# A change to a kernel

A Trainium2 kernel in raw Bass. Each change is traced through the code before it is run; then its result is given, and at the end why.

## The inputs

From the reference program:

~~~python
D_MODEL = 2048
BATCH = 1
SEQ = 256
DEPTH = 1
CTX_LEN = 256
GRID_W = 64
A_HEADS = 8
A_DK = 128
A_DV = 128
A_WIDTH = A_HEADS * A_DK
B_WIDTH = 1024
CONV_W = 3
D_FF = 5632
CHUNK = 64
EPS = 1e-6
REC_COLS = 4 * A_WIDTH
IN_COLS = REC_COLS + A_WIDTH + 3 * B_WIDTH + 2 * D_MODEL
N_META = 16
BLOCK_Q = 128
SB_HEADS = 8
SB_HEAD_DIM = 128
SB_WIDTH = SB_HEADS * SB_HEAD_DIM
DIFF_HEADS = 8
DIFF_QK_DIM = 64
DIFF_V_DIM = 2 * DIFF_QK_DIM
DIFF_QK_WIDTH = DIFF_HEADS * 2 * DIFF_QK_DIM
DIFF_WIDTH = DIFF_HEADS * DIFF_V_DIM
MIX_WIDTH = SB_WIDTH + DIFF_WIDTH
IN_SIZES = (SB_WIDTH, SB_WIDTH, SB_WIDTH, SB_WIDTH,
            DIFF_QK_WIDTH, DIFF_QK_WIDTH, DIFF_WIDTH, DIFF_WIDTH)
IN_WIDTH = 4 * SB_WIDTH + 2 * DIFF_QK_WIDTH + 2 * DIFF_WIDTH
ROPE_THETA = 500000.0
ROT_DIM = DIFF_QK_DIM // 4
RMS_EPS = 1e-6
SUBLN_EPS = 1e-5
_drawn_inputs = setup_inputs
def setup_inputs(seed=0):
    out = dict(first_inputs(seed))
    for name, value in second_inputs(seed + 1).items():
        if name != "x":
            out[name + "_2"] = value
    return out
def setup_inputs(seed=0):
    import zlib
    import numpy as np
    out = dict(_drawn_inputs(seed))
    spreads = {}
    factors = {'ctx': 8.0,
     'c_ctx': 8.0,
     'norm1_g': 6.082,
     'lb_raw': 8.0,
     'a_norm_g': 8.0,
     'norm2_g': 8.0,
     'ffn_db': 8.0,
     'norm_w_2': 3.953,
     'q_norm_w_2': 8.0,
     'k_norm_w_2': 7.693,
     'lambda_q1_2': 4.045,
     'lambda_k1_2': 2.941,
     'subln_w_2': 8.0}
    for name, (base, spread) in spreads.items():
        noise = np.random.default_rng([zlib.crc32(name.encode()), seed]).standard_normal(out[name].shape)
        drawn = base * np.exp(spread * noise) if base else spread * noise
        out[name] = __import__('jax').numpy.asarray(drawn.astype(out[name].dtype))
    for name, factor in factors.items():
        out[name] = (out[name] * factor).astype(out[name].dtype)
    return out
~~~

## The kernel

This version passes the check below. Parts that the changes do not touch are left out, as marked.

~~~python
from contextlib import ExitStack
import numpy as np
import concourse.bass as bass
from concourse import mybir
F32 = mybir.dt.float32
F32R = mybir.dt.float32r
U32 = mybir.dt.uint32
ACT = mybir.ActivationFunctionType
ALU = mybir.AluOpType
AX = mybir.AxisListType
P = 128
D = 2048
KD = D // P
T = 256
HEADS = 8
FF = 5632 // P
NMETA = 16
# ... lines 18 to 27 left out
PHASES = [
# ... lines 29 to 36 left out
    ("down", 8, "ssssssss"),
# ... lines 38 to 67 left out
SBW = sum(w for _, _, w in SBQ)
# ... lines 69 to 102 left out
def build(nc, xct, metat, crow, vec, con1, con2, wts, wdown, park, outt):
    ctx = ExitStack()
    with ctx:
        base = 8320
        def at(name, kb, shape, dt=F32):
            return nc.alloc_sbuf_tensor_at(name, shape, dt, offset=base + int(kb * 1024))
        def sem(name):
            return ctx.enter_context(nc.semaphore(name))
# ... lines 111 to 113 left out
        HX = at("hx", 66.1875, [P, 4, KD, T], F32R)
# ... lines 115 to 129 left out
        MRG = at("mrg", 150.1875, [P, 2, KD, T], F32R)
# ... lines 131 to 215 left out
        OD = at("od", b0 + 12.25, [P, T])
# ... lines 217 to 221 left out
        ACC = ctx.enter_context(nc.psum_tensor("acc", [P, 4, 512], F32))
# ... lines 223 to 269 left out
        def vcd(name, j):
            return VEC[:, bass.ds(VCOLS[name][0] + j, 1)]
# ... lines 272 to 288 left out
        def halves(ph):
            return ((0, DH), (DH, DT)) if ph == "down" else ((0, 8), (8, 16))
        def row_bank(i):
            return (AUX, ACC)[i % 2][:, 3, :]
        block = ctx.enter_context(nc.Block())
        @block.sync
        def _(sp):
            def fetch(ph, i, p):
                u, u4 = unit(ph, i, p)
                if ph == "down":
                    src = wdown[bass.ds(u - UNIT0[ph], 1)].rearrange("a p t n -> (a p) t n")
                    sp.dma_start(RAW[:, p % 4, 0:DT, :], src).then_inc(raw_full[p % 4], 16)
                else:
                    w = u if UNIT0[ph] < UNIT0["down"] else u - 64
                    src = wts[bass.ds(w, 1)].rearrange("a p t n -> (a p) t n")
# ... lines 304 to 356 left out
            with sp.Fori(0, ITERS["down"]) as i:
                for p in range(8):
                    load("down", i, p)
# ... lines 360 to 370 left out
        def _(pool):
# ... lines 372 to 386 left out
            pool.wait_ge(mm_half, 2 * PROD0["down"])
# ... lines 388 to 393 left out
        def _(act):
# ... lines 395 to 398 left out
            def hi(ph, i, p, only=(0, 1)):
# ... lines 400 to 404 left out
                for h in only:
                    a, b = (halves(ph) if p < L else ((0, 8), (8, 16)))[h]
                    need = 2 if ph == "down" and p == L else h + 1
# ... lines 408 to 461 left out
            def rec_gate(i, d):
                done("rec", i, 2 * d)
                act.wait_ge(bank_free, prod_index("rec", i, 2 * d) - 3)
                A.activation(SG[:, d].rearrange("p s t -> p (s t)"), ACC[:, d, :], ACT.Sigmoid).then_inc(gate_sig, 1)
# ... lines 466 to 468 left out
            def rec_query(i):
                done("rec", i, 6)
                act.wait_ge(bank_free, prod_index("rec", i, 0))
                A.activation(SGQ[:], ACC[:, 3, 0:T], ACT.Sigmoid).then_inc(gate_sig, 1)
            def rec_state(i):
                act.wait_ge(s_mm, 1 + i + 1)
                A.activation(ST[:, :, bass.ds(i, 1), :].rearrange("p s a d -> p s (a d)"),
# ... lines 476 to 514 left out
            def mix_yb_high(i):
                x = lambda d: YAB[:, d, bass.ds(i, 1), 0:T].rearrange("p a t -> p (a t)")
# ... lines 517 to 523 left out
            def mix_ya_high(i):
                x = lambda d: YAB[:, d, bass.ds(i, 1), 0:T].rearrange("p a t -> p (a t)")
                act.wait_ge(ya_made, i + 1)
                A.activation(x(0), YT[:], ACT.Copy).then_inc(ya_high, 1)
            def mix_head(i, peeled):
                f = FG[:, :, bass.ds(i, 1), :].rearrange("p d a t -> p d (a t)")
                qf = QF[:, bass.ds(i, 1), :].rearrange("p a t -> p (a t)")
# ... lines 531 to 553 left out
                A.activation(GS[:], ACC[:, 0, 0:T], ACT.Silu).then_inc(bank_free, 1)
# ... lines 555 to 559 left out
                A.activation(SCB[:], ACC[:, 1, 0:T], ACT.Copy).then_inc(bank_free, 1)
# ... lines 561 to 569 left out
            def merge_columns(i, peeled=False):
                ph = "merge0" if peeled else "merge"
                for jj in range(4):
# ... lines 573 to 582 left out
                    A.activation(GA[:], ACC[:, b % 4, 0:T], ACT.Sigmoid).then_inc(gate_sig, 1)
                    hi(ph, i, p2)
                    done(ph, i, p1)
                    A.activation(GB[:], ACC[:, (b + 1) % 4, 0:T], ACT.Sigmoid).then_inc(gate_sig, 1)
# ... lines 587 to 594 left out
            def out_squares(i, last=False):
                for jj in range(4):
# ... lines 597 to 601 left out
                    A.activation(SQ2[:, jj % 2, :], X1[:, bass.ds(4 * i + jj, 1), :].rearrange("p a t -> p (a t)"),
# ... lines 603 to 619 left out
            def up_columns(i, peeled=False):
                for jj in range(2):
                    first = peeled and jj == 0
# ... lines 623 to 628 left out
                    A.activation(AT[:, 1:5, 1:GRID + 1], ACC[:, 2 * jj, 0:T].rearrange("p (r c) -> p r c", c=GRID), ACT.Copy)
                    A.activation(CV[:], ACC[:, 2 * jj, 0:T], ACT.Identity, scale=vcd("dw", 4 * FF + j),
                                 bias=vcd("db", j)).then_inc(a_copied, 1)
                    hi("up", i, 2 * jj + 2, (1,) if first else (0, 1))
                    if first:
# ... lines 634 to 640 left out
            def down_columns(i, last=False):
# ... lines 642 to 644 left out
                for jj in range(2):
# ... lines 646 to 650 left out
                    for q in range(4):
                        hi("down", i, 4 * jj + q + 1)
                        if tail and q == 1:
                            done("down", i, 4)
                            high(0, 10)
                        if tail and q == 2:
                            done("down", i, 5)
# ... lines 658 to 660 left out
                    act.wait_ge(bank_free, prod_index("down", i, 4 * jj + 3) + 1)
                    act.wait_ge(s3_added, 1 + 2 * i + jj)
                    x = XF[:, bass.ds(2 * i + jj, 1), :].rearrange("p a t -> p (a t)")
# ... lines 664 to 666 left out
            with act.Fori(0, ITERS["down"] - 1) as i:
                down_columns(i)
            down_columns(ITERS["down"] - 1, True)
# ... lines 670 to 731 left out
        def _(pe):
            for one in (kd_tr, v_tr, s_mm, o_mm, ss2_mm, ss3_mm, d_sc, dv_tr, d_av, b_z, bv_tr, b_av):
                pe.sem_inc(one, 1)
            def mm(*a, **k):
                return pe.matmul(*a, **k)
            def prod(ph, i, p, xh, xl, out, groups=None, bank_wait=None, between=None,
# ... lines 738 to 744 left out
                for h, (a, b) in enumerate(halves(ph)):
# ... lines 746 to 748 left out
                    for k in range(a, b):
# ... lines 750 to 753 left out
                        first, last = groups(k) if groups else (k == 0, k == n - 1)
                        o = out(k)
                        mm(o, HI[:, slot, k, 0:P], xh(k), start=first, stop=False)
                        mm(o, HI[:, slot, k, 0:P], xl(k), start=False, stop=False)
                        ins = mm(o, LO[:, slot, k, 0:P], xh(k), start=False, stop=last)
                    ins.then_inc(mm_half, 1)
            def rows(i, p):
                u, u4 = unit("mod1", i, p)
                pe.wait_ge(raw_full[p], 16 * (u4 + 1))
                for k in range(KD):
                    j = 32 * (k % 4)
                    ins = mm(row_bank(i)[j:j + 32, p * P:(p + 1) * P], CS32[:, k, :], RAW[:, p, k, :], start=k < 4,
                             stop=k >= KD - 4, tile_position=(0, j))
                ins.then_inc(mm_half, 2)
            def turns(i):
# ... lines 769 to 771 left out
                for p in range(4):
                    ins = mm(AUX[:, 1 + i % 2, 2 * p:2 * p + 2], ROW[:, i % 2, p * P:(p + 1) * P], vc("sel", 0, 2), start=True, stop=True)
                ins.then_inc(col_mm, 1)
            pe.wait_ge(c_silu, 1)
            xch, xcl = (lambda k: HX[:, 0:3:2, k, 0:T]), (lambda k: HX[:, 1:4:2, k, 0:T])
# ... lines 777 to 780 left out
            def early_step(s, k, high, low):
                if k % 8 == 0:
                    pe.wait_ge(lo_half, 2 * s + k // 8 + 1)
                o = ACC[:, s, :].rearrange("p (s t) -> p s t", s=2)
                mm(o, high, xch(k), start=k == 0, stop=False)
                mm(o, high, xcl(k), start=False, stop=False)
                ins = mm(o, low, xch(k), start=False, stop=k == KD - 1)
# ... lines 788 to 795 left out
            for i in range(ITERS["mod1"]):
                for p in range(4):
# ... lines 798 to 800 left out
                    if i == 0 and p == 3:
                        pe.wait_ge(sq1_read, 4)
                        mm(AUX[:, 0, :], ONESR[:], SS1[:].rearrange("p s t -> p (s t)"), start=True, stop=True).then_inc(ss1_mm, 1)
# ... lines 804 to 825 left out
            def rec_state(i):
# ... lines 827 to 829 left out
                for d in range(2):
                    for t in range(2):
                        ins = mm(AUX[:, 2, d * P:(d + 1) * P], KDT[:, 2 * d + t, :], VCT[:, t, :], start=t == 0, stop=t == 1)
                ins.then_inc(s_mm, 1)
            def rec_query(ph, i, p, between=None):
                prod(ph, i, p, lambda k: HX[:, 0, k, 0:T], lambda k: HX[:, 1, k, 0:T], lambda k: ACC[:, 3, 0:T],
# ... lines 836 to 839 left out
            def rec_head(i, second=False):
                for p in range(3):
                    prod("rec", i, 2 * p, xch, xcl, lambda k: ACC[:, p, :].rearrange("p (s t) -> p s t", s=2),
# ... lines 843 to 853 left out
            def mix_level(i, l):
# ... lines 855 to 857 left out
                for t in range(2):
                    far = t if l < LEVELS - 1 else 1 - t
                    ins = mm(AUX[:, l % 2, t * P:(t + 1) * P], k[:, t * P:(t + 1) * P], q[:, far * P:(far + 1) * P],
                             start=True, stop=True)
                ins.then_inc(tile_mm, 1)
            def mix_same(i):
                pe.wait_ge(ks_ready, i + 1)
                pe.wait_ge(ya_ready, i)
                for t in range(2):
                    ins = mm(AUX[:, 2, t * P:(t + 1) * P], KS[:, t * P:(t + 1) * P], QK[:, 0, t * P:(t + 1) * P], start=True, stop=True)
                ins.then_inc(tile_mm, 1)
            def mix_outputs(i):
                pe.wait_ge(tile_read, 9 * i + 9)
                pe.wait_ge(qs_ready, i + 1)
                pe.wait_ge(on_ready, i)
                for t in range(2):
                    o = AUX[:, 3, t * P:(t + 1) * P]
                    for s in range(2):
                        mm(o, SC[:, s, t * P:(t + 1) * P], VT[:, s, bass.ds(i * P, P)], start=s == 0, stop=False)
                    for d in range(2):
                        ins = mm(o, QS[:, d, t * P:(t + 1) * P], ST[:, d, bass.ds(i, 1), :].rearrange("p a d -> p (a d)"),
                                 start=False, stop=d == 1)
                ins.then_inc(o_mm, 1)
            def mix_turn(i, last=False):
                pe.wait_ge(on_ready, i + 1)
                if not last:
                    pe.wait_ge(tile_read, 9 * i + 10)
                for t in range(2):
                    ins = pe.transpose(AUX[:, 2, T + t * P:T + (t + 1) * P], ON[:, t, :], c1("ident"))
                ins.then_inc(on_tr, 1)
            def mix_head(i, peeled):
                xh, xl = (lambda k: HX[:, 0, k, 0:T]), (lambda k: HX[:, 1, k, 0:T])
                prod("mix", i, 0, xh, xl, lambda k: ACC[:, 0, 0:T], between=None if peeled else lambda: mix_level(i - 1, 7))
                if peeled:
                    pe.wait_ge(s_ready, 1 + HEADS)
                else:
                    mix_outputs(i - 1)
                mix_same(i)
                mix_level(i, 0)
                prod("mix", i, 1, xh, xl, lambda k: ACC[:, 1, 0:T], between=lambda: mix_level(i, 1))
                if not peeled:
                    mix_turn(i - 1)
                mix_level(i, 2)
                prod("mix", i, 2, xh, xl, lambda k: ACC[:, 2, 0:T], between=lambda: mix_level(i, 3))
                mix_level(i, 4)
                prod("mix", i, 3, xh, xl, lambda k: ACC[:, 3, 0:T], between=lambda: mix_level(i, 5))
                mix_level(i, 6)
            mix_head(0, True)
            with pe.Fori(1, ITERS["mix"]) as i:
                mix_head(i, False)
            def merge_columns(i, peeled=False):
                xh, xl = (lambda k: HX[:, 0, k, 0:T]), (lambda k: HX[:, 1, k, 0:T])
                ph = "merge0" if peeled else "merge"
                for jj in range(4):
                    p, p1, p2, _ = merge_places(jj, peeled)
                    b = 3 * jj
                    first = peeled and jj == 0
                    prod(ph, i, p, xh, xl, lambda k: ACC[:, b % 4, 0:T],
                         between=(lambda: mix_level(HEADS - 1, 7)) if first else None,
                         lo_at=used(ph, i, p) - 2 if peeled and jj == 1 else None)
                    if first:
                        mix_outputs(HEADS - 1)
                    prod(ph, i, p1, xh, xl, lambda k: ACC[:, (b + 1) % 4, 0:T])
                    if first:
                        mix_turn(HEADS - 1, True)
                        pe.wait_ge(yb_ready, 1 + HEADS)
                    prod(ph, i, p2, lambda k: YAB[:, 2 - 2 * (k // 8), k % 8, 0:T], lambda k: YAB[:, 3 - 2 * (k // 8), k % 8, 0:T],
                         lambda k: ACC[:, (b + 2) % 4, (1 - k // 8) * T:(2 - k // 8) * T], lambda k: (k % 8 == 0, k % 8 == 7),
                         between=(lambda: pe.wait_ge(ya_ready, 1 + HEADS)) if first else None)
            merge_columns(0, True)
            with pe.Fori(1, ITERS["merge"]) as i:
                merge_columns(i)
            def out_columns(i, peeled=False):
                for jj in range(4):
                    prod("out", i, 2 * jj, lambda k: MRG[:, 0, k, 0:T], lambda k: MRG[:, 1, k, 0:T], lambda k: ACC[:, jj, 0:T],
                         inputs=mrg_ready if peeled and jj == 0 else None, each=4,
                         lo_at=used("out", i, 2 * jj) - 2 if peeled and jj == 1 else None)
            out_columns(0, True)
            with pe.Fori(1, ITERS["out"]) as i:
                out_columns(i)
# ... lines 938 to 945 stand in the diff
            pe.wait_ge(sq2_done, 1 + KD)
            mm(AUX[:, 0, 0:T], ONESR[:], SQ2[:, 1, :], start=False, stop=True).then_inc(ss2_mm, 1)
            spare_products(SPARE[0])
            def up_step(p, k):
                slot = prod_index("up", 0, p) % 2
                if k % 8 == 0:
                    pe.wait_ge(lo_half, used("up", 0, p) + k // 8 + 1)
                o = ACC[:, p, 0:T]
                mm(o, HI[:, slot, k, 0:P], HXU[:, 0, k, 0:T], start=k == 0, stop=False)
                mm(o, HI[:, slot, k, 0:P], HXU[:, 1, k, 0:T], start=False, stop=False)
                return mm(o, LO[:, slot, k, 0:P], HXU[:, 0, k, 0:T], start=False, stop=k == KD - 1)
            pe.wait_ge(bank_free, prod_index("up", 0, 1) - 3)
            for n in range(KD + BEHIND):
                if n < KD:
                    if n in NORM2:
                        if 0 < NORM2.index(n) < len(SPARE):
                            spare_products(SPARE[NORM2.index(n)])
                        pe.wait_ge(hx2_ready, NORM2.index(n) + 1)
                    ins = up_step(0, n)
                    if n % 8 == 7:
                        ins.then_inc(mm_half, 1)
                if n >= BEHIND:
                    ins = up_step(1, n - BEHIND)
            ins.then_inc(mm_half, 2)
            def up_units(i, places):
                for p in places:
                    prod("up", i, p, lambda k: HXU[:, 0, k, 0:T], lambda k: HXU[:, 1, k, 0:T], lambda k: ACC[:, p, 0:T])
            up_units(0, (2, 3))
            with pe.Fori(1, ITERS["up"]) as i:
                up_units(i, range(4))
            with pe.Fori(0, ITERS["down"]) as i:
                for jj in range(2):
                    for q in range(4):
                        p = 4 * jj + q
                        u = prod_index("down", i, p)
                        if jj == 0:
                            pe.wait_ge(s_hidden, 1 + DT * (q + 1))
                        prod("down", i, p, lambda k: SH[:, DT * q + k, 0:T], lambda k: SL[:, DT * q + k, 0:T],
                             lambda k: ACC[:, jj, 0:T], lambda k: (q == 0 and k == 0, q == 3 and k == DT - 1),
                             bank_wait=u - 4 if q == 0 else False)
            def last_squares():
                pe.wait_ge(sqm_sum, 1)
                mm(AUX[:, 2, 0:NMETA], ONESR[:], SQMS[:], start=True, stop=True)
                pe.wait_ge(s3_added, 1 + KD)
                for m in range(2):
                    mm(AUX[:, m, 0:T], ONESR[:], S3[:, m, :], start=True, stop=False)
                pe.wait_ge(sq3_done, 1 + KD)
                pe.wait_ge(sq3f_done, 1 + KD)
                for m in range(2):
                    ins = mm(AUX[:, m, 0:T], ONESR[:], SQ3[:, 1, m, :], start=False, stop=True)
                ins.then_inc(ss3_mm, 1)
            def attn_head(i, peeled):
                def proj(p, meta, between=None, inputs=None, needs=None, bank_wait=None):
                    a = 0 if meta else NMETA
                    prod("attn", i, p, lambda k: U2[:, 0, k, a:TA], lambda k: U2[:, 1, k, a:TA],
                         lambda k: ACC[:, p % 4, 0:TA - a], between=between, inputs=inputs, needs=needs,
                         bank_wait=bank_wait)
                def tokens_major(src, bank):
                    for n, (a, w) in enumerate(((0, P), (P, P), (2 * P, NMETA))):
                        ins = pe.transpose(AUX[0:w, bank, n * P:(n + 1) * P], src[:, a:a + w], c1("ident"))
                    return ins
                if peeled:
                    proj(0, False, between=last_squares, inputs=u2_ready, needs={k: k + 1 for k in range(KD)},
                         bank_wait=PROD0["attn"] - 4)
                    pe.wait_ge(met_ready, 2)
                else:
                    proj(0, False)
                proj(1, True)
                proj(2, True)
                if peeled:
                    pe.wait_ge(lam_prod, 1)
                    pe.wait_ge(at_const, 1)
                    mm(AUX[:, 3, 0:2], ONEP[:], SMALL[:, 14:16], start=True, stop=True).then_inc(lam_mm, 1)
                    pe.wait_ge(in_con2, 16)
                    pe.wait_ge(rs3_done, 1)
                    pe.wait_ge(rs4_done, 1)
                pe.wait_ge(d_sq, i + 1)
                pe.wait_ge(mix_ready, 1 + 2 * i)
                mm(AUX[:, 0, 0:TA], c2("blk64"), DR[:, 0, :], start=True, stop=True)
                mm(AUX[:, 1, 0:TA], c2("blk64"), DR[:, 1, :], start=True, stop=True).then_inc(d_ms, 1)
# ... lines 1026 to 1030 left out
                for c in range(2):
                    r = slice(64 * c, 64 * c + 64)
                    mm(AUX[:, c, 0:P + NMETA], DQK[r, 0, NMETA:NMETA + P], DQK[r, 1, 0:P + NMETA], start=True, stop=True)
                    ins = mm(AUX[:, c, P + NMETA:P + NMETA + TA], DQK[r, 0, NMETA + P:TA], DQK[r, 1, :], start=True, stop=True)
# ... lines 1035 to 1037 left out
                for key, (a, q, w) in enumerate(SBQ):
                    ins = mm(AUX[:, 1, a:a + w], SKF[:, key * P:(key + 1) * P], SQF[:, q:q + w], start=True, stop=True)
# ... lines 1040 to 1053 left out
                mm(AUX[:, 0, 0:T], DVT[:, 0, :], WTS[:, NMETA + P:NMETA + P + T], start=True, stop=False)
                mm(AUX[:, 0, T - P - NMETA:T], DVT[:, 1, :], WTS[:, 0:NMETA + P], start=False, stop=False)
                mm(AUX[:, 0, T - NMETA:T], DVT[:, 2, :], WTS[:, SBW - NMETA:SBW], start=False, stop=True).then_inc(d_av, 1)
# ... lines 1057 to 1061 left out
                mm(AUX[:, 1, 0:SBW], c2("tri"), LZ[:], start=True, stop=False)
                mm(AUX[:, 1, q:T], ONEP[:], LZ[:, a1:a1 + w], start=False, stop=False)
                mm(AUX[:, 1, q:q + 2 * w].rearrange("p (a b) -> p a b", b=w)[:, :, w - NMETA:w], ONEP[:],
# ... lines 1065 to 1067 left out
                mm(AUX[:, 2, 0:T], ON128[:], OD[:], start=True, stop=True).then_inc(d_oms, 1)
                proj(7, False)
                pe.wait_ge(b_a, i + 1)
                mm(AUX[:, 3, 0:T], SVT[:, 0, :], AZ[:, 0:T], start=True, stop=False)
                mm(AUX[:, 3, q:T], SVT[:, 1, :], AZ[:, a1:a1 + w], start=False, stop=False)
                mm(AUX[:, 3, T - NMETA:T], SVT[:, 2, :], AZ[:, a2:a2 + NMETA], start=False, stop=True).then_inc(b_av, 1)
# ... lines 1074 to 1077 left out
            with pe.Fori(0, ITERS["proj"]) as i:
                for p in range(4):
                    prod("proj", i, p, lambda k: MIX[:, 0, k, 0:T], lambda k: MIX[:, 1, k, 0:T], lambda k: ACC[:, p, 0:T],
                         inputs=mix_ready, needs=head_order if p == 0 else {KD: 0})
        @block.vector
        def _(dve):
# ... lines 1084 to 1100 left out
            def mod_unit(ph, i, p, col, row):
                dve.wait_ge(raw_full[p % 4], 16 * (unit(ph, i, p)[1] + 1))
                w = RAW[:, p % 4].rearrange("p k n -> p (k n)")
                V.scalar_tensor_tensor(w, w, 1.0, row[:], ALU.mult, ALU.mult,
                                       accum_out=MODV[:, bass.ds(col, 1), 0:1].rearrange("p a b -> p (a b)")
# ... lines 1106 to 1142 left out
            def inputs(j):
                dve.wait_ge(h1_aff, j + 1)
                hh, hl = HX[:, 0:3:2, j, 0:T], HX[:, 1:4:2, j, 0:T]
# ... lines 1146 to 1183 left out
            def rec_head(i, peeled):
                def head(t, d):
                    return t[:, d, bass.ds(i, 1), :].rearrange("p a t -> p (a t)")
                def gate(d):
                    dve.wait_ge(gate_sig, 3 * i + d + 1)
                    l0 = LBV[:, 0, bass.ds(HEADS * d + i, 1)]
                    l1 = LBV[:, 1, bass.ds(HEADS * d + i, 1)]
# ... lines 1191 to 1220 left out
                V.tensor_copy(VS[:].rearrange("p s t -> p (s t)"), ACC[:, 2, :]).then_inc(bank_free, 1)
# ... lines 1222 to 1230 left out
                V.tensor_copy(VT[:, :, bass.ds(i * P, P)], AUX[:, 1, 0:T].rearrange("p (t d) -> p t d", t=2)).then_inc(vt_ready, 1)
# ... lines 1232 to 1234 left out
                V.tensor_tensor(QF[:, bass.ds(i, 1), :].rearrange("p a t -> p (a t)"), ACC[:, 3, 0:T], SGQ[:],
# ... lines 1236 to 1256 left out
            def mix_ya(i):
                x = lambda d: YAB[:, d, bass.ds(i, 1), 0:T].rearrange("p a t -> p (a t)")
                dve.wait_ge(on_tr, i + 1)
                V.scalar_tensor_tensor(YT[:], AUX[:, 2, T:2 * T], vc("anorm"), GS[:], ALU.mult, ALU.mult).then_inc(ya_made, 1)
            def mix_ya_low(i):
                x = lambda d: YAB[:, d, bass.ds(i, 1), 0:T].rearrange("p a t -> p (a t)")
                dve.wait_ge(ya_high, i + 1)
                V.tensor_tensor(x(1), YT[:], x(0).bitcast(F32), ALU.subtract).then_inc(ya_ready, 1)
            def mix_yb_low(i):
                x = lambda d: YAB[:, d, bass.ds(i, 1), 0:T].rearrange("p a t -> p (a t)")
# ... lines 1267 to 1281 left out
            def mix_head(i, peeled):
                def level(l):
# ... lines 1284 to 1286 left out
                    ar, qk = (bass.AP(t[:].tensor, 2 * T, [[4 * T, P]] + both) for t in (AR, QK))
                    q, row = (QLB, 2 * T) if l % 3 == 2 else (QLA, 4 * T)
                    q = bass.AP(q[:].tensor, l % 3 % 2 * 2 * T, [[row, P], [2 * h, blocks], [h, 2], [1, h]])
# ... lines 1290 to 1301 left out
                    if l < LEVELS - 1:
                        even, odd = (bass.AP(this[:].tensor, o, [[row, P], [2, 3 * blocks // 2]]) for o in (0, 1))
                        mark(V.tensor_tensor(bass.AP(after[:].tensor, 0, [[3 * (P, T)[l % 2], P], [1, 3 * blocks // 2]]), even, odd, ALU.mult))
                    tt = bass.AP(this[:].tensor, blocks + 1, [[row, P], [2, blocks], [-(blocks + 1), 2], [0, h]])
                    mark(V.tensor_tensor(ar, ar, tt, ALU.mult))
                qf = QF[:, bass.ds(i, 1), :].rearrange("p a t -> p (a t)")
# ... lines 1308 to 1332 left out
                V.tensor_tensor(UP[:, 1:T + 1], ACC[:, 2, 0:T], SCB[:], ALU.mult).then_inc(bank_free, 1)
# ... lines 1334 to 1347 left out
                V.tensor_tensor(SCB[:], ACC[:, 3, 0:T], SGG[:], ALU.mult).then_inc(bank_free, 1)
# ... lines 1349 to 1356 left out
            def merge_columns(i, peeled=False):
                ph = "merge0" if peeled else "merge"
                for jj in range(4):
                    p, p1, p2, after = merge_places(jj, peeled)
                    b, j = 3 * jj, 4 * i + jj
                    first = peeled and jj == 0
                    extra = lambda m: mod_unit(ph, i, m, 2 * KD + KINDS[ph][:m].count("m") - (jj if m < p2 else jj + 1), CROWB)
                    if first:
# ... lines 1365 to 1369 left out
                    if first:
# ... lines 1371 to 1375 left out
                    if first:
                        dve.wait_ge(in_crowb, 16)
                    if first:
# ... lines 1379 to 1382 left out
                    if not first:
# ... lines 1384 to 1386 left out
                    V.tensor_tensor(M1[:], ACC[:, (b + 2) % 4, 0:T], GA[:], ALU.mult).then_inc(bank_free, 1)
                    V.tensor_tensor(M2[:], ACC[:, (b + 2) % 4, T:2 * T], GB[:], ALU.mult).then_inc(bank_free, 1)
# ... lines 1389 to 1391 left out
                    o = lambda s: MRG[:, s, bass.ds(j, 1), 0:T].rearrange("p a t -> p (a t)")
# ... lines 1393 to 1405 left out
            def out_columns(i, peeled=False):
                for jj in range(4):
                    j = 4 * i + jj
                    first = peeled and jj == 0
                    if first:
                        lo("out", i, 2 * jj + 2)
                    mod_unit("out", i, 2 * jj + 1, 5 * KD + j, CROWB)
                    if not first:
# ... lines 1414 to 1418 left out
                    x1 = X1[:, bass.ds(j, 1), :].rearrange("p a t -> p (a t)")
                    g1 = MODV[:, bass.ds(32 + j, 1), 0:1].rearrange("p a b -> p (a b)")
                    V.scalar_tensor_tensor(x1, ACC[:, jj, 0:T], g1, x1, ALU.mult, ALU.add).then_inc(bank_free, 1)
# ... lines 1422 to 1453 left out
            def up_columns(i, peeled=False, last=False):
                for jj in range(2):
                    j = 2 * i + jj
                    first = peeled and jj == 0
# ... lines 1458 to 1467 left out
                    for n, rc in enumerate(taps[1:], 1):
                        a, w = tap(*rc)
                        if n == 4:
                            lo("up", i, 2 * jj + 2, (1,) if first else (0,))
                        if peeled and n == 6:
                            if first:
# ... lines 1474 to 1485 left out
                    if last and jj == 1:
                        lo("down", 0, 1)
                    dve.wait_ge(cv_sig, 1 + j + 1)
                    done("up", i, 2 * jj + 1)
                    V.tensor_tensor(CV2[:], ACC[:, 2 * jj + 1, 0:T], S1[:], ALU.mult).then_inc(bank_free, 1)
                    dve.wait_ge(bank_free, prod_index("up", i, 2 * jj + 1) + 1)
                    o = lambda t: t[:, bass.ds(j, 1), 0:T].rearrange("p a t -> p (a t)")
# ... lines 1493 to 1501 left out
            def down_columns(i, first=False, last=False):
                def low(a, b):
# ... lines 1504 to 1507 left out
                for jj in range(2):
                    j = 2 * i + jj
                    tail = last and jj == 1
                    for q in range(4):
                        if tail and q == 2:
                            done("down", i, 5)
                            low(0, 3)
                        if tail and q == 3:
                            done("down", i, 6)
                            low(3, 6)
                            lo("down", i, 8, (0,))
                            low(6, 8)
                            lo("down", i, 8, (1,))
                            low(8, 12)
                        elif not (first and jj == 0 and q == 0):
                            lo("down", i, 4 * jj + q + 1)
# ... lines 1524 to 1533 left out
                    done("down", i, 4 * jj + 3)
                    dve.wait_ge(in_x1b, 16)
                    xf = XF[:, bass.ds(j, 1), :].rearrange("p a t -> p (a t)")
                    g2 = MODV[:, bass.ds(80 + j, 1), 0:1].rearrange("p a b -> p (a b)")
                    V.scalar_tensor_tensor(xf, ACC[:, jj, 0:T], g2, xf, ALU.mult, ALU.add).then_inc(bank_free, 4)
                    if tail:
                        low(12, 15)
                    dve.wait_ge(bank_free, prod_index("down", i, 4 * jj + 3) + 1)
                    dve.wait_ge(s3_added, 1 + 2 * i + jj)
                    V.scalar_tensor_tensor(SQ3[:, jj, 1, :], xf, AM1[:, bass.ds(j, 1), 1:2].rearrange("p a b -> p (a b)"), xf,
                                           ALU.mult, ALU.mult).then_inc(sq3f_done, 1)
                    if tail:
                        low(15, 16)
            down_columns(0, first=True)
            with dve.Fori(1, ITERS["down"] - 1) as i:
                down_columns(i)
            down_columns(ITERS["down"] - 1, last=True)
# ... lines 1551 to 1569 left out
            def attn_head(i, peeled):
                def take(p, dst, n):
                    done("attn", i, p)
                    V.tensor_tensor(dst, ACC[:, p % 4, 0:n], RTOK[:, TA - n:TA], ALU.mult).then_inc(bank_free, 1)
                def mixed(g):
                    o = lambda s: MIX[:, s, bass.ds(2 * i + 1 - g, 1), 0:T].rearrange("p a t -> p (a t)")
# ... lines 1576 to 1639 left out
                V.tensor_copy(bass.AP(WTS[:].tensor, 0, [[SBW, NMETA], [SBW - NMETA, 2], [1, NMETA]]), ends).then_inc(d_wt, 1)
# ... lines 1641 to 1654 left out
                for c in range(2):
                    x = XF[:, bass.ds(2 * i + c, 1), :].rearrange("p a t -> p (a t)")
# ... lines 1657 to 1676 left out
            def put(i, p):
                done("proj", i, p)
                V.tensor_tensor(OUTS[:, bass.ds(4 * i + p, 1), :].rearrange("p a t -> p (a t)"), ACC[:, p, 0:T], XF[:, bass.ds(4 * i + p, 1), :].rearrange("p a t -> p (a t)"),
# ... lines 1680 to 1714 left out
def kernel(**inputs):
# ... lines 1716 to 1729 left out
    order = []
    for j in range(KD):
        order += [wm[j], wm[KD + j]]
    order += [wi[b] for b in (8, 16, 24, 0)]
    for h in range(1, HEADS):
        for n, b in enumerate((8, 16, 24, 0)):
            order += [wi[b + h], wmt[2 * KD + 4 * h + n]]
    for h in range(HEADS):
        order += [wi[b + h] for b in (32, 48, 56, 40)]
    for j in range(KD):
        order += [wi[64 + j], wi[80 + j]] + ([wmt[2 * KD + 2]] if j == 3 else [])
        order += [pba[j], wmt[4 * KD + j]] + [wmt[2 * KD + n] for n in {1: (0,), 2: (1,), 3: (3,)}.get(j, ())]
    for j in range(KD):
        order += [wo[j], wmt[5 * KD + j]]
    for j in range(FF):
        order += [wu[j], wu[FF + j]]
    for h in range(HEADS):
        order += [w2[b + h] for b in (32, 40, 48, 0, 8, 16, 24, 56)]
    by_head = [HEADS * (1 - n % 2) + n // 2 for n in range(KD)]
    order += [wo2[j][:, by_head] for j in range(KD)]
    wts = np.stack(order)
# ... lines 1751 to 1776 left out
~~~

## The check

Each version is built for the chip and then run in the instruction-level simulator with its race detector on. The run must end, and the outputs must be finite and agree with the reference within bounds. A version can fail by a data race, a semaphore race, a deadlock, NaN or inf, wrong values, a read of memory that it has not written, or a refusal by the build. The simulator fills memory that was never written with NaN and refuses most reads of bytes that still belong to an earlier tile.

## Change 1, to the kernel above

~~~diff
--- before.py
+++ after.py
@@ -938,8 +938,54 @@
             def spare_products(n):
                 for _ in range(n):
                     mm(ACC[:, 2, 0:T], MRG[:, 0, 0, 0:P], MRG[:, 0, 1, 0:T], start=True, stop=True)
+            def read_orders():
+                HW, MW = HX[:].tensor, MRG[:].tensor
+                def step(order, byte, width, k, low=False, start=True):
+                    step_w, first = {"down": (1, 0), "wide": (64, 0)}[order]
+                    w = bass.AP(HW, byte // 4 + first, [[4 * KD * T, P], [step_w, P]])
+                    at, dims, to, od = {
+                        "256": (0, [[1, T]], 0, [[1, T]]),
+                        "272": (0, [[1, T + NMETA]], 0, [[1, T + NMETA]]),
+                        "512": (0, [[1, 2 * T]], 0, [[1, 2 * T]]),
+                        "two": (0, [[KD * T, 2], [1, T]], 0, [[T, 2], [1, T]]),
+                        "pairs": (112, [[-16, 8], [P, 2], [1, 16]], 112, [[-16, 8], [P, 2], [1, 16]]),
+                        "rising": (0, [[16, 8], [P, 2], [1, 16]], 0, [[16, 8], [P, 2], [1, 16]]),
+                        "pairs2": (240, [[-16, 16], [KD * T, 2], [1, 16]], 240, [[-16, 16], [T, 2], [1, 16]]),
+                        "rising2": (0, [[16, 16], [KD * T, 2], [1, 16]], 0, [[16, 16], [T, 2], [1, 16]]),
+                        "sum": (0, [[KD * T, 2], [1, T]], 0, [[0, 2], [1, T]]),
+                        "sum4": (112, [[KD * T, 2], [-16, 8], [P, 2], [1, 16]], 112, [[0, 2], [-16, 8], [P, 2], [1, 16]]),
+                    }[width]
+                    x = bass.AP(MW, k * T + (KD * T if low else 0) + at, [[2 * KD * T, P]] + dims)
+                    out = bass.AP(ACC[:].tensor, 2 * 512 + to, [[4 * 512, P]] + od)
+                    mm(out, w, x, start=start, stop=True, skip_group_check=True)
+                AT_LOW = 17408
+                for width in ("256", "pairs"):
+                    for d in (64, 0, 128, 192):
+                        for k in range(12):
+                            step("down", 512 * k + d, width, k)
+                            step("down", 512 * k + d, width, k, True)
+                            step("down", AT_LOW + 512 * k + d, width, k)
+                for order, width in (("down", "two"), ("down", "512"), ("down", "pairs2"), ("wide", "two")):
+                    for d in (64, 0, 128, 192):
+                        for k in range(15):
+                            step(order, (2048 if order == "wide" else 512) * k % 16384 + d, width, k)
+                for d in (64, 0, 128, 192):
+                    for k in range(12):
+                        step("down", 512 * k + d, "272", k)
+                for d in (64, 0, 128, 192):
+                    for k in range(12):
+                        step("down", 512 * k + d, "pairs2", k)
+                        step("down", AT_LOW + 512 * k + d, "pairs", k)
+                for k in range(12):
+                    step("down", AT_LOW + 512 * k + 64, "256", k)
+                    step("down", 512 * k + 64, "sum", k, start=False)
+                for d in (64, 0, 128, 192):
+                    for k in range(12):
+                        step("down", AT_LOW + 512 * k + d, "pairs", k)
+                        step("down", 512 * k + d, "sum4", k, start=False)
             pe.wait_ge(bank_free, prod_index("up", 0, 2) - 3)
             spare_products(4)
+            read_orders()
             pe.wait_ge(s2_added, 1 + KD)
             mm(AUX[:, 0, 0:T], ONESR[:], S2[:], start=True, stop=False)
             spare_products(3)
~~~

### Trace

1. The diff has one hunk, in the tensor engine's stream before the norm-2 sum. `read_orders` builds hand-made patterns: stationary operand from `HX`, moving operand from `MRG`, output in `ACC` bank 2. One call is added after `spare_products(4)` and before `pe.wait_ge(s2_added, 1 + KD)`. No semaphore, allocation or later wait is altered.

2. Sizes. `HX` is `[P, 4, KD, T]` F32R: 4·16·256 = 16384 elements, 65536 bytes per partition, from 66.1875 KiB to 130.1875 KiB past base. `MRG` is `[P, 2, KD, T]`: 8192 elements, 32 KiB. The partition steps are `4 * KD * T` = 16384 for `w`, `2 * KD * T` = 8192 for `x` and `4 * 512` for `out`. Each is exactly one row of its tensor, which the Trainium skill's SBUF page requires of dim 0.

3. Does a weight read leave `HX`? First trip, "down", d=64, k=0: element 16, then 128 with step 1, ending at 143. Highest low-part trip: 17408 + 512·11 + 192 = 23232 bytes, element 5808, last 5935. "wide": `2048 * k % 16384 + d` parses as the product modulo 16384, plus d. k=7 gives 14336, k=8 gives 0, k=14 gives 12288. The highest is 14336+192 = 14528 bytes, element 3632, plus 127·64 = 8128, so 11760. That is below 16384, and all offsets divide by 4. In bounds.

4. Does a moving read leave `MRG`?
 - "256" low: 4096 + 11·256 + 255 = 7167.
 - "512", k=14: 3584 + 511 = 4095.
 - "272", k=11: 2816 + 271 = 3087.
 - "two", k=14: 3584 + 4096 + 255 = 7935.
 - "pairs": start 112, eight steps of -16 reach 0; with +128 and a run of 16 they cover 0..255.
 - "pairs2": 240 down to 0, twice, 4096 apart.
 - "sum4": the pairs cover 0..255, in both halves.

 All stay at or below 8191.

5. Does an output leave the bank? The start is 1024, bank 2. "512", "two" and "pairs2" end at 1024+511, "272" at 1024+271, and the others stay within 256. The largest count is 512, the limit of one fp32 bank. Input and output counts agree: 2·256 for "sum", 2·8·2·16 = 512 for "sum4".

6. Is bank 2 free in its whole width? The line before is `pe.wait_ge(bank_free, prod_index("up", 0, 2) - 3)`, the release of the product four earlier, which is the last `out` product into `ACC[:, 2, 0:T]`. The existing spare products rely on it already. The new columns T:2T share that bank, and the printed readers in this phase take only `ACC[:, jj, 0:T]`. The next real product there is `up_units(0, (2, 3))`, whose `k == 0` has `start=True` and overwrites.

7. Do stray written-bits hurt anyone? `start=True` clears bits of bank 2 only. The norm sum lives in `AUX` bank 0 and begins after the call; the up products 0 and 1 use banks 0 and 1. "sum" and "sum4" use `start=False` after a `start=True` matmul over columns 0:T, so they add onto written finite data. Nothing reads the result. The zero-step output names each element twice; the rule against this on the DMA page concerns DMA destinations, and for a matmul output the Trainium skill does not say. `skip_group_check=True` is passed for the group rule.

8. Is `sum4` encodable? It has a partition dim and four later dims. The SBUF page describes an operand as a start address with step/count pairs in a 4-D layout, with the partition count held apart. Four pairs fit that description, though whether the builder's matmul takes all four is not shown. Negative steps lie in signed range, and the wide weight step of 64 is small. Operands are F32R from SBUF and F32 to PSUM, the same kinds as existing products.

9. Who wrote the `MRG` bytes? `out_columns` reads `MRG[:, 0, k, 0:T]` and `MRG[:, 1, k, 0:T]` for all k, gated by `mrg_ready`. All 32 KiB were therefore written and observed before this point. A later overlay of `MRG` in the printed flow comes in the up phase, behind `ss2_mm` and up products. PE matmuls complete in program order, so their increments cover the added reads.

10. Who owns the `HX` bytes now? Halves 0 and 1 were read in full by the mix and merge products, and halves 2 and 3 by the `rec` products through `xch` and `xcl`, so no byte under that name is unwritten. The question is overlays: "wide" reaches element 11760, into third 16 KiB part, and "down" covers roughly the first 8 KiB plus 17–23 KiB. If `HXU` sits there, its writers announce `hx2_ready`; they need the norm-2 factor, which needs `ss2_mm`, incremented after the call. That closes in the PE's order.

11. Could `X1`, `SQ2` or `S2` lie there? The vector engine writes the last `X1` column in `V.scalar_tensor_tensor(x1, ACC[:, jj, 0:T], g1, x1, ...)` for jj=3, and `bank_free` in step 6 covers only the product before it. An overlay of `X1` with the wide reads could therefore race. The allocation lines for `X1`, `HXU`, `SQ2` and `S2` are left out. The printed placements leave 130.1875 to 150.1875 KiB between `HX` and `MRG`, 20 KiB, where the 16 KiB of `X1` would fit. No printed line places a concurrent writer inside `HX`.

12. Can the added work hang anything? No added instruction waits or increments. Other engines waiting on `ss2_mm` or `mm_half` only wait longer. The counts 4·12·3·2 + 4·60 + 48 + 96 + 24 + 96 = 792 matmuls are finite.

13. Weighing. Bounds, bank width, accumulation and downstream results close. The riskiest new access is the "wide" read of `HX`, closed against later reuse by the `ss2_mm` increment that follows it, and open only for overlays in unseen lines. Next is the builder's acceptance of the five-dim, zero-step output. The forecast is that the discarded matmuls leave the outputs unchanged.

Verdict before the run: it passes the check (chance of passing: 66 in 100).

### Result

The version was refused by the build.

~~~text
AssertionError: Matmult output 0 (acc): the access pattern [[2048, 128], [0, 2], [1, 256]] ([step, count] pairs, steps in elements) names some elements more than once. No semaphore wait can go between two writes of one instruction, and bass does not define which of them stays (an accumulating DMA loses additions). Name each element once, or split the instruction into several, each waiting for the one before to complete.
  line 988, in _: read_orders()
  line 981, in read_orders: step("down", 512 * k + 64, "sum", k, start=False)
  line 960, in step: mm(out, w, x, start=start, stop=True, skip_group_check=True)
  line 736, in mm: return pe.matmul(*a, **k)
~~~

## Trying a fix

The message rejects the output pattern [[2048, 128], [0, 2], [1, 256]] of matmul output 0, `acc`. Its 2048 is `4 * 512`, 128 is `P`, and the pair [0, 2] with [1, 256] comes from the "sum" entry's `[[0, 2], [1, T]]`: two passes over the same 256 columns in one instruction. Change 1 set it off with `step("down", 512 * k + 64, "sum", k, start=False)`. Step 7 noticed the repeat but set the rule aside for matmul outputs. The "sum4" entry has the same `[0, 2]` and would be refused next. A repair has to name each column once per instruction and still add both halves of `MRG`. The existing "256" and "pairs" widths cover exactly those halves when called once with `low` false and once with it true, both with `start=False`.

~~~diff
--- before.py
+++ after.py
@@ -953,6 +953,4 @@
                         "pairs2": (240, [[-16, 16], [KD * T, 2], [1, 16]], 240, [[-16, 16], [T, 2], [1, 16]]),
                         "rising2": (0, [[16, 16], [KD * T, 2], [1, 16]], 0, [[16, 16], [T, 2], [1, 16]]),
-                        "sum": (0, [[KD * T, 2], [1, T]], 0, [[0, 2], [1, T]]),
-                        "sum4": (112, [[KD * T, 2], [-16, 8], [P, 2], [1, 16]], 112, [[0, 2], [-16, 8], [P, 2], [1, 16]]),
                     }[width]
                     x = bass.AP(MW, k * T + (KD * T if low else 0) + at, [[2 * KD * T, P]] + dims)
@@ -979,9 +977,11 @@
                 for k in range(12):
                     step("down", AT_LOW + 512 * k + 64, "256", k)
-                    step("down", 512 * k + 64, "sum", k, start=False)
+                    for low in (False, True):
+                        step("down", 512 * k + 64, "256", k, low, start=False)
                 for d in (64, 0, 128, 192):
                     for k in range(12):
                         step("down", AT_LOW + 512 * k + d, "pairs", k)
-                        step("down", 512 * k + d, "sum4", k, start=False)
+                        for low in (False, True):
+                            step("down", 512 * k + d, "pairs", k, low, start=False)
             pe.wait_ge(bank_free, prod_index("up", 0, 2) - 3)
             spare_products(4)
~~~

Both repeated outputs become two matmuls that name each of the 256 columns once. Each pair follows a `start=True` matmul over the same columns, so both add onto written data in queue order. The matmul count rises by 12 + 48, from 792 to 852, with no new wait. The highest moving element is 7167 of 8191. The widths used already built earlier in `read_orders`. The remaining risk is an overlay of `HX` in unprinted lines, which the refused build never reached. Chance of passing: 77 in 100.

The patched version read memory that it had not written, or went out of bounds.

~~~text
RuntimeError: Attempt to read data for sbuf tensor hx_52 (id: 9) accessed memory that's potentially conflicting with
  - yab_53 (line 108, 
~~~

### A second try, on top of the first

The run shows the first fault gone: the version built, and a second fault that it hid now shows. The message names a read of `hx_52` whose bytes conflict with `yab_53`; the rest is cut. The merge products read `HX` parts 0 and 1 together with all of `YAB`, so `YAB` likely lies over parts 2 and 3, dead after the `rec` products. The "down" weights end at 5935. The "wide" ones add 127·64 = 8128 to their start: at k=1, d=64 that is 528 + 8128 = 8656. A repair has to keep the step of 64 inside live bytes. `MRG` is live, read in full by the `out` products, with 8192 elements. Starts 4 bytes apart end at 48 + 14 + 8128 = 8190.

~~~diff
--- before.py
+++ after.py
@@ -943,5 +943,6 @@
                 def step(order, byte, width, k, low=False, start=True):
                     step_w, first = {"down": (1, 0), "wide": (64, 0)}[order]
-                    w = bass.AP(HW, byte // 4 + first, [[4 * KD * T, P], [step_w, P]])
+                    wide = order == "wide"
+                    w = bass.AP(MW if wide else HW, byte // 4 + first, [[(2 if wide else 4) * KD * T, P], [step_w, P]])
                     at, dims, to, od = {
                         "256": (0, [[1, T]], 0, [[1, T]]),
@@ -967,5 +968,5 @@
                     for d in (64, 0, 128, 192):
                         for k in range(15):
-                            step(order, (2048 if order == "wide" else 512) * k % 16384 + d, width, k)
+                            step(order, (4 if order == "wide" else 512) * k % 16384 + d, width, k)
                 for d in (64, 0, 128, 192):
                     for k in range(12):
~~~

The "wide" weights keep their step of 64 and 60 distinct starts, but read `MRG`, whose 8192 elements hold the highest one, 8190. "down" reads of `HX` stay below 8192, apart from where `YAB` likely lies. No count or space changes. Two risks remain: an unprinted tile over the lower half of `HX`, which the cut message might also list, and an early writer over `MRG` after the last `out` product. Both rest on left-out lines. Chance of passing: 73 in 100.

The patched version passed the check.

The passing run confirms that the two patches together cure both faults for the check; it tested no hunk alone, and the patched version was not run on a chip. The patch gives up the one-instruction sums and the wide walk through `HX` in steps of 2048 bytes. The second try says that the "wide" weights keep 60 distinct starts, but the count changed: modulo 16384 the old walk had 8 starts for each of four `d`, 32 in all, and the new one has 60. The place of `YAB` rests on left-out lines. "The highest moving element is 7167" holds for the split calls; "two" reaches 7935.

## Why change 1 failed

The first rule comes from the build's message: one instruction's output may name an element only once, because no wait can go between its two writes. `skip_group_check=True` does not lift it, and the printed products before the change have no repeated output.

The first try's run brought out the second rule: the simulator refuses most reads, under the old tile's name, of bytes that another tile has taken. Before the change, the printed reads of the upper two parts of `HX` ended with the `rec` products, and the mix and merge products read only parts 0 and 1.

On a chip. The build refuses this version, so no program exists and nothing reaches a chip.

The trace in hindsight. Step 7 went wrong. It noticed that "The zero-step output names each element twice" and set the matter aside because the rule on the DMA page concerns DMA destinations. The Trainium skill's DMA page gives the reason for that rule: no semaphore wait can go between two writes of one DMA. The build's message applies the same reason to a matmul output, and the printed `[[0, 2], [1, T]]` shows the repeat at once.

Step 7 rightly tied `skip_group_check=True` to the group rule, which has no bearing here. Step 13 ranked the "wide" read above this and named a "five-dim, zero-step output", which describes only "sum4"; the three-pair "sum" is built first and is the one refused.

The worry about the "wide" read was sound. The first try's run names a read of `hx_52` without its line, and the second try, which moved only the "wide" weights out of `HX`, passed. Step 10 showed that every part of `HX` had once been written, then asked only about `HXU`; step 11 asked about `X1`, `SQ2` and `S2`. Neither asked about `YAB`, which the first try's run names. The patched version keeps the "wide" reads out of `HX`, so its pass does not settle whether any of the tiles in step 11 lies under them. The total of 792 matmuls and the bounds in steps 3 to 5 recount correctly, but staying inside a tensor does not show that its bytes are still its own.

To carry over. When a hand-built access pattern is used as an instruction's output, a matmul's included, look for a step of 0 with a count above 1 and count distinct elements against writes: this builder refuses an output that names an element twice, even when nothing reads it. For a hand-built read, check also that no other tile has taken the bytes since the tensor's last use of them.
